# A change to a kernel

A Trainium2 kernel in Tile. Each change is traced through the code before it is run; then its result is given, and at the end why.

## The inputs

From the reference program:

~~~python
D_MODEL = 1024
BATCH = 1
SEQ = 2048
DEPTH = 1
EPS = 1e-6
N_HEADS_ATT = 8
N_KV_HEADS = 2
HEAD_DIM_ATT = 64
GROUP_SIZE = N_HEADS_ATT // N_KV_HEADS
WINDOW = 128
BLOCK = 128
N_HEADS_M = 4
HEAD_DIM_M = 128
CHUNK = 128
CONV_WIDTH = 3
ATT_Q = N_HEADS_ATT * HEAD_DIM_ATT
ATT_KV = N_KV_HEADS * HEAD_DIM_ATT
M_W = N_HEADS_M * HEAD_DIM_M
MIX_WIDTH = ATT_Q + M_W
N_GATES = 4 * N_HEADS_M
IN_SIZES = [ATT_Q, ATT_KV, ATT_KV, M_W, M_W, M_W, M_W, N_GATES]
IN_COLS = int(sum(IN_SIZES))
IN_SPLITS = [int(s) for s in np.cumsum(IN_SIZES)[:-1]]
D_FF = ((8 * D_MODEL // 3 + 255) // 256) * 256
N_MOD = 6
kernel_name = "hymba_style_attn_mlstm_encoder_layer"
_drawn_inputs = setup_inputs
def setup_inputs(seed: int = 0) -> dict:
    key = jax.random.key(seed)
    ks = jax.random.split(key, 20)
    nrm = lambda k, shape, scale: jax.random.normal(k, shape, jnp.float32) * scale
    gain = lambda k, shape: 1.0 + 0.02 * jax.random.normal(k, shape, jnp.float32)
    fb = jnp.linspace(3.0, 6.0, N_HEADS_M, dtype=jnp.float32)
    b_gates = jnp.concatenate([
        nrm(ks[8], (DEPTH, N_HEADS_M), 0.1),
        fb + nrm(ks[9], (DEPTH, N_HEADS_M), 0.1),
        nrm(ks[10], (DEPTH, N_HEADS_M), 0.1),
        fb + nrm(ks[11], (DEPTH, N_HEADS_M), 0.1),
    ], axis=-1)
    return {
        "x": nrm(ks[0], (BATCH, SEQ, D_MODEL), 1.0),
        "c": nrm(ks[1], (BATCH, D_MODEL), 1.0),
        "w_mod": nrm(ks[2], (DEPTH, D_MODEL, N_MOD * D_MODEL), D_MODEL ** -0.5),
        "b_mod": nrm(ks[3], (DEPTH, N_MOD * D_MODEL), 0.02),
        "g_norm1": gain(ks[4], (DEPTH, D_MODEL)),
        "w_in": nrm(ks[5], (DEPTH, D_MODEL, IN_COLS), D_MODEL ** -0.5),
        "conv_w": nrm(ks[6], (DEPTH, CONV_WIDTH, 2 * M_W), CONV_WIDTH ** -0.5),
        "conv_b": nrm(ks[7], (DEPTH, 2 * M_W), 0.02),
        "b_gates": b_gates,
        "sink": nrm(ks[12], (DEPTH, N_HEADS_ATT), 0.5),
        "g_attn_out": gain(ks[13], (DEPTH, ATT_Q)),
        "g_mlstm_out": gain(ks[14], (DEPTH, M_W)),
        "w_out": nrm(ks[15], (DEPTH, MIX_WIDTH, D_MODEL), MIX_WIDTH ** -0.5),
        "g_norm2": gain(ks[16], (DEPTH, D_MODEL)),
        "w_ffn_in": nrm(ks[17], (DEPTH, D_MODEL, 2 * D_FF), D_MODEL ** -0.5),
        "w_ffn_out": nrm(ks[18], (DEPTH, D_FF, D_MODEL), D_FF ** -0.5),
        "g_final": gain(ks[19], (D_MODEL,)),
    }
def setup_inputs(seed=0):
    import zlib
    import numpy as np
    out = dict(_drawn_inputs(seed))
    spreads = {}
    factors = {'g_norm1': 6.535,
     'conv_b': 200.0,
     'sink': 8.0,
     'g_attn_out': 63.798,
     'g_mlstm_out': 100.645,
     'g_norm2': 13.715,
     'g_final': 22.283}
    for name, (base, spread) in spreads.items():
        noise = np.random.default_rng([zlib.crc32(name.encode()), seed]).standard_normal(out[name].shape)
        drawn = base * np.exp(spread * noise) if base else spread * noise
        out[name] = __import__('jax').numpy.asarray(drawn.astype(out[name].dtype))
    for name, factor in factors.items():
        out[name] = (out[name] * factor).astype(out[name].dtype)
    return out
~~~

## The kernel

This version passes the check below. Parts that the changes do not touch are left out, as marked.

~~~python
import math
from collections import deque
from contextlib import ExitStack
from itertools import chain, islice
import concourse.bass as bass
import concourse.tile as tile
from concourse import mybir
from concourse.masks import make_identity
from concourse._compat import with_exitstack
F32 = mybir.dt.float32
F32R = mybir.dt.float32r
BF16 = mybir.dt.bfloat16
# ... lines 13 to 18 left out
P = 128
T = 2048
D = 1024
# ... lines 22 to 35 left out
):
# ... lines 37 to 77 left out
    def rsqrt(pl, v, n, d, tag, bufs=2):
# ... lines 79 to 87 left out
        for _ in range(3):
# ... lines 89 to 96 left out
    def beat(k=1):
# ... lines 98 to 101 left out
        for _, f, args in sorted(due, key=lambda e: e[0]):
# ... lines 103 to 116 left out
    def split(src, hi, lo):
        act.activation(hi, src, AF.Copy)
        dve.tensor_tensor(lo, src, hi.bitcast(F32), SUB)
# ... lines 120 to 193 left out
    def cols_steps(c0):
# ... lines 195 to 200 left out
        hi = pl.tile([P, D], F32R, tag=f"w{i}h", name="whi", bufs=1)
        lo = pl.tile([P, D], F32R, tag=f"w{i}l", name="wlo", bufs=1)
        act.activation(hi, r, AF.Copy)
        for u in range(4):
            q = slice(u * 256, (u + 1) * 256)
            pool.tensor_tensor(lo[:, q], r[:, q], hi[:, q].bitcast(F32), SUB)
            yield v(hi), v(lo)
    def proj_cols(c0):
        *_, w = cols_steps(c0)
# ... lines 210 to 221 left out
    s1 = xs.enter_context(tc.tile_pool(name="sx", bufs=2, side="left", reuse_waits="tile"))
    with tc.tile_pool(name="sw", bufs=2, side="right", reuse_waits="tile") as sw:
# ... lines 224 to 228 left out
        rows = [s1.tile([n, P], F32, name="rows", bufs=1) for n in (N_A, N_B)]
        sp.dma_start(c8, c.rearrange("o (a b) -> (o a) b", b=P))
        for src, o, n in ((g_norm1, O_G1, 8), (b_mod, O_BM, 48)):
            act.dma_start(rows[0][o:o + n, :], src.rearrange("o (a b) -> (o a) b", b=P))
# ... lines 233 to 250 left out
        def columns_of(z, o, n):
            ps = bank("ad"[z], "colps")
            pe.transpose(ps[:, :n], rows[z], ident[:n, :n])
# ... lines 254 to 297 left out
        def mod_row(m):
            for z in range(2):
# ... lines 300 to 313 left out
                hi = sw.tile([P, 512], F32R, tag="macch", name="macch", bufs=1)
                lo = sw.tile([P, 512], F32R, tag="maccl", name="maccl", bufs=1)
                split(acc, hi, lo)
                yield True
                ps = bank("c", "modrow")
                pe.matmul(ps, ones_r, hi, start=True, stop=False)
                pe.matmul(ps, ones_r, lo, start=False, stop=True)
# ... lines 321 to 344 left out
        for src, o, n in ((g_norm2, O_G2, 8), (conv_b, O_CB, 8), (conv_w[0], O_CW, 24), (g_attn_out, O_GA, 4), (g_mlstm_out, O_GM, 4)):
            sp.dma_start(rows[1][o - N_A:o - N_A + n, :], src.rearrange("o (a b) -> (o a) b", b=P))
# ... lines 347 to 394 left out
        acc = [s1.tile([P, 512], F32, tag="macc", name="macc") for _ in range(2)]
# ... lines 396 to 416 left out
        ssq1, ssq2 = (s1.tile([P, 4], F32, tag="ssq", name="ssq") for _ in range(2))
# ... lines 418 to 457 left out
        for n in range(NB):
# ... lines 459 to 467 left out
            for i in range(4):
# ... lines 469 to 479 left out
                for j, _ in enumerate(nat_mm(n, i, pa, pv, range(6 if tt < 3 else 0, KT))):
# ... lines 481 to 512 left out
    def conv_tile(j, h):
# ... lines 514 to 517 left out
        prev = None
# ... lines 519 to 521 left out
        def finish(a, n, at):
            t = s2.tile([P, 512], F32, tag="ctanh", name="ctanh")
            put_soon(at, act.activation, t, a, AF.Tanh)
            put_soon(at + 4, dve.scalar_tensor_tensor, a, t, 1.0, a, ADD, MUL)
            put_soon(at + 9, sp.dma_start, qk_d[j, h, n], a)
        for n in range(NB):
# ... lines 528 to 532 left out
            if prev is not None:
                act.activation(prev[:, 511:512], edge[:, 2 * n:2 * n + 1], AF.Identity, bias=prev[:, 511:512], scale=w2)
                act.activation(a[:, 0:1], edge[:, 2 * n - 1:2 * n], AF.Identity, bias=a[:, 0:1], scale=w0)
            put_soon(7, sides, a, ps)
            if prev is not None:
                put_soon(9, finish, prev, n - 1, 1)
            prev = a
        put_soon(15, finish, prev, NB - 1, 1)
    def qk_att(pl, tags, j):
        w = next_cols()
        for n in range(NB):
# ... lines 544 to 546 left out
            hi = pl.tile([P, 512], F32R, tag=tags[0][0], name="qhi", bufs=tags[0][1])
            lo = pl.tile([P, 512], F32R, tag=tags[1][0], name="qlo", bufs=tags[1][1])
            s = 0.125 if j < 4 else 1.0
            act.activation(hi, ps, AF.Copy, scale=s)
            put_soon(6, dve.scalar_tensor_tensor, lo, ps, s, hi.bitcast(F32), MUL, SUB)
            at = 8
            for i in range(2):
                rs = slice(i * 64, (i + 1) * 64)
                for y, t in enumerate((hi, lo)):
                    for z in range(1 if j < 4 else 2):
                        o = qst_d[2 * j + i, y * 64:(y + 1) * 64, ts] if j < 4 else kst_d[i, y, z * 64:(z + 1) * 64, ts]
                        at += 2
                        put_soon(at, sp.dma_start, o, t[rs].bitcast(F32))
    oslots = deque()
    def o_tiles(heads, blocks, ws_):
        if not ws_:
            ws_.extend(proj_cols(C_OM + h * P) for h in heads)
        for n in blocks:
            for h, w in zip(heads, ws_):
# ... lines 566 to 740 left out
    class Unit:
# ... lines 742 to 770 left out
        def transpose(self, i):
# ... lines 772 to 776 left out
            hi = s3.tile([P, 512], F32R, tag="apth", name="apth", bufs=3)
            lo = s3.tile([P, 512], F32R, tag="aptl", name="aptl", bufs=3)
            split(tp, hi, lo)
            self.pt.append((hi, lo))
        def values(self, i):
# ... lines 782 to 785 left out
            hi, lo = self.pt[i]
            pe.matmul(self.o, self.v[:, i, :], hi, start=(i == 0), stop=False)
            pe.matmul(self.o, self.v[:, i, :], lo, start=False, stop=(i == self.nk - 1))
            if i == self.nk - 1:
                t = s3.tile([64, 512], F32, tag="at", name="at")
# ... lines 791 to 891 left out
    def w_out_load(c_, k):
        r = [s2.tile([P, 2, 256], F32, tag="mqk", name=t, bufs=4) for t in ("bx", "by")]
        for t, k_ in zip(r, (k, k + 4)):
# ... lines 895 to 902 left out
    def w_out_ops():
# ... lines 904 to 908 left out
        for n, (c_, k) in enumerate(at_):
            at = 30 + 24 * n + 10 * (n > 3)
            cs = slice(c_ * 256, (c_ + 1) * 256)
            yield at + 3
            bx, by = ready.popleft()
            pool.tensor_tensor(bx, bx, gb[c_], MUL)
            yield at + 6
            pool.tensor_tensor(by, by, gb[c_], MUL)
            yield at + 8
            for o in out_:
                sp.dma_start(*o)
            yield at + 11
# ... lines 921 to 927 left out
            yield at + 19
# ... lines 929 to 931 left out
        yield at + 34
# ... lines 933 to 971 left out
    for _ in range(6):
# ... lines 973 to 980 left out
    s3 = s3s.enter_context(tc.tile_pool(name="s3", bufs=2, side="right", reuse_waits="tile"))
# ... lines 982 to 1002 left out
    wo = []
    def start_wo(u):
        hl = [[big(4 * u + 2 * z + i, "wo") for i in range(2)] for z in range(2)]
        wo.append(hl)
        for i in range(2):
            sp.dma_start(hl[1][i].bitcast(F32), wo_d[u, 2 * i:2 * i + 2].rearrange("k p t -> p k t"))
    def finish_wo(u):
        for hi, lo in zip(*wo[u]):
            act.activation(hi, lo.bitcast(F32), AF.Copy)
            dve.tensor_tensor(lo, lo.bitcast(F32), hi.bitcast(F32), SUB)
    class Pair:
# ... lines 1014 to 1027 left out
        def square(self, i, sq):
            act.activation(sq, self.a[:, i], AF.Square)
            pool.tensor_tensor(sq[:, 0:2], sq[:, 0:2], sq[:, 2:4], ADD)
            pool.tensor_tensor(sq[:, 0], sq[:, 0], sq[:, 1], ADD)
# ... lines 1032 to 1053 left out
        def hi(self):
# ... lines 1055 to 1058 left out
        def lo(self):
            t = self.ops[self.u]
            dve.tensor_tensor(t[:, 1, :], self.f, t[:, 0, :].bitcast(F32), SUB)
        def both(self):
            self.hi()
            self.lo()
    def columns(ps, i, sq):
        pe.matmul(ps[:, i:i + 1], sq[:, 0], ones[:, 0:1], start=True, stop=True)
# ... lines 1067 to 1089 left out
    nxt = Pair(0)
    chain0 = first_pair(nxt)
    order = [(bi, kv) for kv in range(KV) for bi in range(NT)]
    ahead = deque(att_loads(*o) for o in order[:2])
    pull(36)
    u1 = u2 = None
    for s_ in range(len(order) + 2):
        if s_ + 2 == NT:
            for g in second:
                finish_fill(g)
            beat(1 << 20)
        u0 = None
        if s_ < len(order):
            u0 = Unit(*ahead.popleft())
        for g in range(4):
            if u0:
                u0.score(g)
            pull(1)
            if u2 and g < 3:
                u2.values(g)
        if s_ + 2 < len(order):
            ahead.append(att_loads(*order[s_ + 2]))
        if u0:
            u0.normalize(s_ in (0, len(order) - 1))
        pull(1)
        for i in range(3):
            if u1:
                u1.transpose(i)
            pull(1 if i == 0 or i == 2 and s_ % 2 else 2)
        u2, u1 = u1, u0
        if s_ > 20:
            next(chain0, None)
    assert next(chain0, None) is None and len(wo) == 2
    finish_wo(0)
    finish_wo(1)
    s3s.close()
    mx = mxs.enter_context(tc.tile_pool(name="mx", bufs=2, side="right", reuse_waits="tile"))
    mring = deque([(mx, "m0"), (mx, "m1")] + [(wp, f"w{i}{z}") for i in (1, 0) for z in "hl"]
                  + [(hp, f"big{i}") for i in range(28, 32)])
    oslots.append((mx, "ms2"))
    def mring_tile(name):
        pl, tag = mring[0]
        mring.rotate(-1)
        return pl.tile([P, 2, 512], F32R, tag=tag, name=name, bufs=1)
    def load_xr(tt):
        xr = mx.tile([P, D], F32, tag="xr", name="xr", bufs=5)
        sp.dma_start(xr, x[tt * P:(tt + 1) * P, :])
        return xr
    def ms2():
        return mx.tile([P, 512], F32, tag="ms2", name="ms2", bufs=1)
    def diag():
        return mx.tile([P, 2, P], F32, tag="dg", name="dg")
    def out_proj(pr, xr, after):
        M0, M1 = slice(0, 512), slice(512, 1024)
        b1, b2, b5 = bank("g", "ops"), bank("c", "ops"), bank("a", "ops")
        for u, (ps, first, i, m) in enumerate(((b1, True, 0, M0), (b2, True, 0, M0), (b1, False, 0, M1), (b5, True, 1, M1),
                                               (b1, False, 1, M1), (b5, False, 0, M1), (b1, False, 1, M0))):
            w, (hi, lo) = pr.ops[u], wo[u]
            for k in range(4):
                ks = slice(k * P, (k + 1) * P)
                mm3(ps, w[:, 0, ks], w[:, 1, ks], hi[k // 2][:, k % 2, :], lo[k // 2][:, k % 2, :],
                    first and k == 0, k == 3, True)
                if k == 3:
                    dve.tensor_tensor(xr[i][:, m], xr[i][:, m], ps, ADD)
                    if u > 4:
                        i = u - 5
                        sp.dma_start(x1_d[(pr.tt + i) * P:(pr.tt + i + 1) * P, :], xr[i])
                    after(u)
                yield True
    rest = ExitStack()
    rest.enter_context(tc.manual_schedule(engines={getattr(mybir.EngineType, e) for e in ("DVE", "Activation", "Pool", "SP")}))
    w1 = w0s.enter_context(tc.tile_pool(name="w1", bufs=2, side="left", reuse_waits="tile"))
    nx2, nx3 = Pair(1), Pair(2)
    nx2.load_a()
    nx2.load_m()
    nx2.load_gate()
    xr = [load_xr(nxt.tt)]
    ps = bank("a", "aps")
    for i in range(2):
        pe.matmul(ps[:, i:i + 1], nxt.t[:, 2 + i], ones[:, 0:1], start=True, stop=True)
# ... lines 1170 to 1175 stand in the diff
        start_wo(u)
    pull(10)
    nxt.scale()
    nxt.sums(nxt.t.rearrange("p k t -> p (k t)"))
    nxt.both()
    nxt.both()
    nxt.s1()
    nxt.s4()
    pull(28)
    ps = bank("a", "aps")
    for i in range(2):
        columns(ps, i, sq[:, i])
    nx2.diagonal(rsqrt(mx, ps[:, :2], 2, 512, "ar"), diag())
    finish_wo(2)
    finish_fill(lasts[2])
    for u in (4, 5):
        start_wo(u)
    xr.append(load_xr(nxt.tt + 1))
    nx3.load_a()
    finish_wo(3)
    pull(26)
    for _ in range(2):
        nxt.both()
    finish_wo(4)
    while fill:
        pull()
    start_wo(6)
    OPS = ("B11", "B21", "T2", "T1", "T3", "B22", "T4")
    class Rows:
        def __init__(self, p, xr):
            self.xr, self.z, self.cs = xr, p // 2, slice(p % 2 * 256, p % 2 * 256 + 256)
            self.ssq = xd.tile([P, 2], F32, tag="ssq", name="ssq")
            self.t, self.n = [], 0
        def square(self, i):
            jk = xd.tile([P, D], BF16, tag="junk", name="junk", bufs=1)
            act.activation(jk, self.xr[i], AF.Square, accum_out=self.ssq[:, i:i + 1])
        def scale(self, r):
            for i in range(2):
                act.activation(self.xr[i], self.xr[i], AF.Copy, scale=r[:, i:i + 1])
        def new(self):
            return xd.tile([P, 512], F32, tag="n2", name="n2", bufs=9)
        def ops(self, u, k):
            return hop_d[0, OPS.index(u), k:k + 2, :, self.cs].rearrange("k p t -> p k t")
        def put(self, u, k, t):
            sp.dma_start(self.ops(u, k), t.rearrange("p (k t) -> p k t", k=2))
        def turn(self, k):
            t = self.new()
            ps = bank("bd"[self.n % 2], "trn")
            self.n += 1
            for j in range(4):
                pe.transpose(ps[:, j * P:(j + 1) * P], self.xr[j % 2][:, (k + j // 2) * P:(k + j // 2 + 1) * P], ident)
            for j in range(2):
                act.activation(t[:, j * 256:j * 256 + 256], ps[:, j * 256:j * 256 + 256], AF.Identity,
                               bias=mod[:, 3, k + j:k + j + 1], scale=gs2[:, k + j:k + j + 1])
            return t
        def step(self, i):
            if self.z == 0:
                if i in (16, 18, 20, 22):
                    self.t.append(self.turn(i - 16))
                if i in (20, 22, 24, 26):
                    g = i // 2 - 10
                    self.put(("B11", "B21")[g // 2], g % 2 * 2, self.t[g])
                return
            if i == 8:
                for g in (0, 2):
                    for u in ("B11", "B21"):
                        t = self.new()
                        sp.dma_start(t.rearrange("p (k t) -> p k t", k=2), self.ops(u, g))
                        self.t.append(t)
            g = 2 * (i > 20)
            if i in (16, 21):
                self.b12 = self.turn(g)
            if i in (18, 23):
                self.b22 = self.turn(g + 4)
            if i in (20, 25):
                g = 2 * (i > 20)
                b11, b12, b22 = self.t[g], self.b12, self.b22
                t3 = wp.tile([P, 512], F32, tag="oth", name="n3", bufs=1) if g else self.new()
                dve.tensor_tensor(t3, b22, b12, SUB)
                dve.tensor_tensor(b12, b12, b11, SUB)
# ... lines 1256 to 1258 left out
                if g:
                    put_off.append(lambda: pool.tensor_tensor(t4, t4, b11, SUB))
                    put_off.append(lambda: self.put("T4", g, t4))
# ... lines 1262 to 1267 left out
    def norm2(hh, z, tags, lead):
        n = BO[2 * hh + z]
        xt = [pools["ff"].tile([P, D], F32, tag="xt", name="x1t", bufs=4) for _ in range(4)]
# ... lines 1271 to 1273 left out
        new = lambda: xp.tile([P, 512], F32, tag="n2", name="n2", bufs=5)
        for _ in range(lead):
# ... lines 1276 to 1291 left out
                yield True
                sp.dma_start(op["B11" if k < 4 else "B21"][k % 4], t)
        else:
            for k in range(4):
                b11, b21, b12, b22, t3 = (new() for _ in range(5))
                sp.dma_start(b11, op["B11"][k])
                sp.dma_start(b21, op["B21"][k])
                turned(b12, xt, k, tags[0], gs2, mod[:, 3, :])
                yield True
                turned(b22, xt, k + 4, tags[1], gs2, mod[:, 3, :])
                yield True
                dve.tensor_tensor(t3, b22, b12, SUB)
                dve.tensor_tensor(b12, b12, b11, SUB)
                dve.tensor_tensor(b11, b22, b12, SUB)
                yield True
                dve.tensor_tensor(b21, b21, b11, SUB)
                for o, t in (("B22", b22), ("T3", t3), ("T1", b12), ("T2", b11)):
                    sp.dma_start(op[o][k], t)
                yield True
                sp.dma_start(op["T4"][k], b21)
    def refill_ops(hh):
        hls = []
        def start(u):
            hls.append([[big(4 * u + 2 * z + i, OPS[u]) for i in range(2)] for z in range(2)])
            for i in range(2):
                sp.dma_start(hls[u][1][i].bitcast(F32), hop_d[hh, u, 2 * i:2 * i + 2].rearrange("k p t -> p k t"))
        def finish(u):
            for hi, lo in zip(*hls[u]):
                act.activation(hi, lo.bitcast(F32), AF.Copy)
                dve.tensor_tensor(lo, lo.bitcast(F32), hi.bitcast(F32), SUB)
        return hls, finish, start
    ring = deque([("big", f"big{i}") for i in range(28, 32)] + [("w", f"w{i}{z}") for i in (1, 0) for z in "hl"]
                 + [("xp", f"r{i}") for i in range(4)])
    pools = {"w": wp, "big": hp}
    def ring_tile(name, shape=(P, 2, 512)):
        pl, tag = ring[0]
        ring.rotate(-1)
        return pools[pl].tile(list(shape), F32R, tag=tag, name=name, bufs=1)
    def load_raw(j):
        v = lambda t: t.rearrange("p (k c) -> p k c", c=P)
        g = wp.tile([P, D], F32, tag="wraw", name="graw", bufs=1)
        a21 = wp.tile([P, 512], F32, tag="oth", name="A21", bufs=1)
        cg, cu = (slice(o + j * P, o + (j + 1) * P) for o in (0, DFF))
        sp.dma_start(v(g), w_ffn_in[:, cg].rearrange("(k p) c -> p k c", p=P))
        sp.dma_start(v(a21), w_ffn_in[0:512, cu].rearrange("(k p) c -> p k c", p=P))
        return (g, a21) if "ff" not in pools and j else (g, a21, load_a22(j))
    def load_a22(j):
        a22 = (pools["ff"].tile([P, 512], F32, tag="tm", name="A22r", bufs=2) if "ff" in pools else
               xd.tile([P, 512], F32, tag="n2", name="A22r", bufs=9))
        sp.dma_start(a22.rearrange("p (k c) -> p k c", c=P),
                     w_ffn_in[512:1024, DFF + j * P:DFF + (j + 1) * P].rearrange("(k p) c -> p k c", p=P))
        return a22
    def weights(raw, early=False, add=pool):
        g, a21, a22 = raw
        a11, a12 = g[:, :512], g[:, 512:]
        ws_ = {}
        def part(n, f):
            t = ws_[n] = ring_tile(n)
            act.activation(t[:, 0, :], f, AF.Copy)
            dve.tensor_tensor(t[:, 1, :], f, t[:, 0, :].bitcast(F32), SUB)
        f1, f2 = (xd.tile([P, 512], F32, tag="n2", name="sf", bufs=9) if early else
                  pools["ff"].tile([P, 512], F32, tag="sf", name="sf", bufs=2) for _ in range(2))
        add.tensor_tensor(f1, a21, a22, ADD)
        add.tensor_tensor(f2, f1, a11, SUB)
        part("A11", a11)
        yield True
        part("A12", a12)
        add.tensor_tensor(a21, a11, a21, SUB)
        yield True
        add.tensor_tensor(a12, a12, f2, SUB)
        part("S2", f2)
        yield True
        part("S1", f1)
        yield True
        part("S3", a21)
        yield True
        part("S4", a12)
        yield True
        part("A22", a22)
        yield [ws_[n] for n in ("A11", "A12", "S2", "S1", "S3", "S4", "A22")]
# ... lines 1372 to 1382 stand in the diff
            def after(u):
                if u == 6:
                    raws.append(load_raw(KH))
                refill(u)
                if u > 2:
                    finish_op(u - 3)
            first_w = weights(first_raw, True)
        fill.append(out_proj(cur, xr0, after))
        for i in range(28):
            if i == 0 and p:
                xr0.append(load_xr(cur.tt + 1))
            if i == 0 and nx2:
                nx2.load_m()
            if i == 12 and nx2:
                nx2.load_gate()
            if i == 9 and nxt:
                xr = [load_xr(nxt.tt)]
            if i == 19:
                nx3 = Pair(p + 3) if p + 3 < NPR else None
                if nx3:
                    nx3.load_a()
            if i == 8 and p == NPR - 2:
                first_raw = load_raw(0)
            pull(1)
            if p == 0:
# ... lines 1408 to 1424 stand in the diff
                    ps = bank("a", "aps")
                    for j in range(2):
                        columns(ps, j, sq[j])
            if put_off and i in (0, 5):
# ... lines 1429 to 1441 stand in the diff
            if nxt:
                if i == 11:
                    nxt.gate()
                if i == 12:
# ... lines 1446 to 1452 stand in the diff
                    prev.scale(r[:, 2:4])
                prev.step(i)
            if p < 4 and i == 25:
                rows = Rows(p, xr0)
                rows.square(0)
            if p == NPR - 1 and i in FIRST:
                nxt_w = next(first_w)
        while fill:
            pull()
    xds.close()
    mxs.close()
    xp = ctx.enter_context(tc.tile_pool(name="xp", bufs=2, side="left", reuse_waits="tile"))
    with tc.tile_pool(name="ff", bufs=1, side="right", reuse_waits="tile") as ff:
        NJ = DFF // P
        def ot(name, shape=(P, 512), dt=F32):
            return ff.tile(list(shape), dt, tag="ot", name=name, bufs=6)
        AOP = {o: i for i, o in enumerate(("A11", "A12", "S4", "A22", "S1", "S2", "S3"))}
        kept = {}
        late = []
        def stores():
            for d, t in late:
                sp.dma_start(d, t)
            late.clear()
        def pair(hh, j, ws_, hop, after=lambda u: None, then=lambda u: None, turn=False):
            add = dve if turn else pool
            def prod(u, ps, first=False):
                w, (hi, lo) = ws_[u], hop[u]
                for k in range(4):
                    ks = slice(k * P, (k + 1) * P)
                    mm3(ps, w[:, 0, ks], w[:, 1, ks], hi[k // 2][:, k % 2, :], lo[k // 2][:, k % 2, :],
                        first and k == 0, k == 3, True)
                after(u)
            def store(o, t):
                late.append((a_d[AOP[o], j % KH, :, hh, :], t))
            half = j // KH
            ps1, ps2, ps5 = bank("g", "fp"), bank("c", "fp"), bank("a", "fp")
            prod(0, ps1, True)
            if not turn:
                stores()
            s1_ = ot("s1")
            act.activation(s1_, ps1, AF.Copy)
            then(0)
            prod(1, ps2, True)
            stores()
            g0, t0, u2, c5, u3 = (ot(n) for n in ("g0", "t0", "u2", "c5", "u3"))
            dve.tensor_tensor(g0, ps2, s1_, ADD)
            then(1)
            prod(2, ps1)
            act.activation(u2, ps1, AF.Copy)
            act.activation(t0, g0, AF.Tanh, scale=0.5)
            dve.scalar_tensor_tensor(g0, t0, 1.0, g0, ADD, MUL)
            then(2)
            prod(3, ps5, True)
            act.activation(c5, ps5, AF.Copy)
            then(3)
            prod(4, ps1)
            act.activation(u3, ps1, AF.Copy)
            add.tensor_tensor(c5, c5, u3, ADD)
            then(4)
            prod(5, ps5)
            dve.tensor_tensor(u2, ps5, u2, ADD)
            act.activation(t0, u2, AF.Tanh, scale=0.5)
            dve.scalar_tensor_tensor(u2, t0, 1.0, u2, ADD, MUL)
            then(5)
            prod(6, ps1)
            a0, a1 = u3, c5
            if not kept:
                a0, a1 = (ff.tile([P, 512], F32, tag=f"ka{i}", name=f"ka{i}", bufs=1) for i in range(2))
            add.tensor_tensor(a1, c5, u2, MUL)
            dve.tensor_tensor(a0, ps1, g0, MUL)
            store(("A11", "A12")[half], a0)
            if half:
                store("A22", a1)
            if half == 0:
                add.tensor_tensor(u2, a0, a1, SUB)
                store("S3", u2)
            then(6)
            if not kept:
                kept[half] = a0, a1
                return
# ... lines 1533 to 1544 left out
        def gate2():
            row = lambda n, dt=F32: ff.tile([P, D], dt, tag="xt", name=n, bufs=4)
            wr, acc, br = [row("wmod") for _ in range(2)], row("macc"), row("brow")
# ... lines 1548 to 1560 left out
            hi, lo = row("macch", F32R), row("maccl", F32R)
            split(acc, hi, lo)
            yield True
            for z in range(2):
                ps, zs = bank("bd"[z], "modrow"), slice(z * 512, (z + 1) * 512)
                pe.matmul(ps, ones_r, hi[:, zs], start=True, stop=False)
                pe.matmul(ps, ones_r, lo[:, zs], start=False, stop=True)
# ... lines 1568 to 1576 left out
        for n, (hh, j) in enumerate(units[:-1]):
# ... lines 1578 to 1583 left out
            def beside(u):
# ... lines 1585 to 1597 left out
                for _ in range(STEPS[u]):
# ... lines 1599 to 1631 left out
        def load_w2(b, k):
            if b < 2:
                if k < 2:
                    t = xp.tile([P, 512], F32, tag="n2", name="w2n", bufs=5)
# ... lines 1636 to 1709 left out
        def root(v0, v1):
# ... lines 1711 to 1716 left out
            for _ in range(3):
# ... lines 1718 to 1735 left out
        sq0 = [xp.tile([P, 2], F32, tag="fssq0", name="fssq0", bufs=8) for _ in range(8)]
# ... lines 1737 to 1739 left out
        def row0_half(i, m, ps):
            z = ra[i][:, M[m]]
            dve.tensor_tensor(z, z, ps, ADD)
            square(ra[i], m, sq0[i][:, m:m + 1])
        def evac(u, i, ps):
# ... lines 1745 to 1754 left out
            elif u == "S4":
                row0_half(i, 1, ps)
                dve.tensor_tensor(sq0[i][:, 1:2], sq0[i][:, 1:2], deps, ADD)
                pool.tensor_tensor(a[:, M[1]], a[:, M[1]], gfb[1], MUL)
            else:
                row0_half(i, 0, ps)
                tt = TO[8 * (i // 4) + i % 4]
                r = root(sq0[i][:, 0:1], sq0[i][:, 1:2])
# ... lines 1763 to 1829 left out
~~~

## The check

Each version is built for the chip and then run in the instruction-level simulator with its race detector on. The run must end, and the outputs must be finite and agree with the reference within bounds. A version can fail by a data race, a semaphore race, a deadlock, NaN or inf, wrong values, a read of memory that it has not written, or a refusal by the build. The simulator fills memory that was never written with NaN and refuses most reads of bytes that still belong to an earlier tile. Tile gives a tile its slot at its first write; tiles of one tag take their slots in the order in which the code first writes them, while other ready work may be reordered; a deadlock over slots is found when the kernel is built. The race detector takes semaphore waits and drains, with what follows from them, as order. Queue order serves between TensorE's matmuls and transposes, except in the row-tile case below; on another engine it does not order a compute instruction's write after an earlier compute instruction's read, whatever the distance. It also counts as data races, when nothing orders them, two engines on one PSUM bank and 32-partition quadrant, reads included; two matmuls from different row tiles of one tiling mode into one bank and quadrant; and two Pool instructions in which different Q7 cores both read or both write the same 16 partitions, the cores being counted from each operand's start partition. A wait on an engine's compute instruction covers its earlier compute instructions. Most reads of SBUF or PSUM bytes last written under another tensor's name are refused, padding included.

## Change 1, to the kernel above

~~~diff
--- before.py
+++ after.py
@@ -1170,6 +1170,7 @@
     nxt.diagonal(rsqrt(w0, ps[:, :2], 2, 512, "ar", 1), nxt.t[:, 0:2])
     finish_fill(lasts[1])
     sq = w1.tile([P, 2, 4, P], F32, tag="msq", name="msq", bufs=1)
+    sq0 = [sq[:, i] for i in range(2)]
     for i in range(2):
         nx2.square(i, sq[:, i])
     for u in (2, 3):
@@ -1372,11 +1373,12 @@
     NPR, KH, raws, put_off = NT // 2, DFF // P // 2, [], []
     xds = ExitStack()
     HI, LO = (5, 12, 17, 19, 21, 23, 25), (5, 13, 18, 20, 22, 24, 26)
+    HI0, LO0 = (5, 18, 21, 22, 24, 26, 27), (5, 20, 21, 23, 25, 26, 27)
     FIRST = (1, 2, 5, 8, 16, 20, 24)
     rows = None
     for p in range(NPR):
         cur, nxt, nx2, xr0 = nxt, nx2, nx3, xr
-        prev, rows, at = rows, None, 8 + int(bool(put_off)) if p else 20
+        prev, rows, at = rows, None, 8 + int(bool(put_off))
         after = lambda u: None
         if p == NPR - 1:
             hop, finish_op, refill = refill_ops(0)
@@ -1408,17 +1410,18 @@
                 if i in (6, 14):
                     for hi, lo in zip(*wo[5 + i // 14]):
                         act.activation(hi, lo.bitcast(F32), AF.Copy)
-                if i in (8, 16):
-                    for hi, lo in zip(*wo[4 + i // 8]):
+                if i in (8, 20):
+                    for hi, lo in zip(*wo[5 + i // 20]):
                         dve.tensor_tensor(lo, lo.bitcast(F32), hi.bitcast(F32), SUB)
-                if i in (3, 12, 13):
+                if i in (3, 12, 16):
                     cur.both()
-                if i == 14:
+                if i == 24:
                     w0s.close()
                     xd = xds.enter_context(tc.tile_pool(name="xd", bufs=2, side="left", reuse_waits="tile"))
             if nx2:
-                if i == (1 if p else 15):
-                    sq = [xd.tile([P, 512], F32, tag="n2", name="msq", bufs=9).rearrange("p (k t) -> p k t", k=4) for _ in range(2)]
+                if i == 1:
+                    sq = ([xd.tile([P, 512], F32, tag="n2", name="msq", bufs=9).rearrange("p (k t) -> p k t", k=4) for _ in range(2)]
+                          if p else sq0)
                     for j in range(2):
                         nx2.square(j, sq[j])
                 if i == at:
@@ -1429,13 +1432,13 @@
                 put_off.pop(0)()
             if prev and i == 2:
                 prev.square(1)
-            if nxt and i == (1 if p else 4):
+            if nxt and i == (3 if p == 1 else 1 if p else 4):
                 nxt.scale()
-            if nxt and i in HI:
+            if nxt and i in (HI if p else HI0):
                 nxt.hi()
-            if nxt and i in LO:
+            if nxt and i in (LO if p else LO0):
                 nxt.lo()
-            if nx2 and i == at + 1:
+            if nx2 and i == (at + 1 if p else 21):
                 parts = [(ps[:, :2], 2, 512)] + ([(prev.ssq, 2, D)] if prev else [])
                 r = rsqrt(mx, parts, 2 * len(parts), None, f"ar{len(parts)}")
                 nx2.diagonal(r, diag())
@@ -1446,7 +1449,7 @@
                     nxt.sums(ms2())
                 if i == 15:
                     nxt.s1()
-                if i == 16:
+                if i == (16 if p else 21):
                     nxt.s4()
             if prev:
                 if i == 11:
~~~

### Trace

1. The hunks, in order.
 - Hunk 1 names `sq0`, two `[P, 4, P]` views of the `msq` tile in pool `w1` (bufs=1).
 - Hunk 2 adds `HI0`, `LO0`; `at` for p=0 falls from 20 to 8.
 - Hunk 3 moves, for p=0, the `wo[6]` subtraction from i=16 to 20, the third `cur.both()` from 13 to 16, and `w0s.close()` with the opening of `xd` from 14 to 24. The squares move from i=15 in `xd` tiles to i=1 in `sq0`.
 - Hunk 4 moves `nxt.scale()` for p=1 from 1 to 3, gives p=0 the new `hi`/`lo` steps, and keeps p=0's `rsqrt`/`diagonal` at 21 now that `at` is 8.
 - Hunk 5 moves p=0's `nxt.s4()` from 16 to 21.

2. Index of the `wo` finish. `if i in (8, 20)` with `wo[5 + i // 20]` gives 5 at i=8 and 6 at i=20. The ACT copies use `5 + i // 14`: 5 at i=6, 6 at i=14. So each `hi` is made before its `lo`. `out_proj` yields once per k, so u starts at pull i=4u: `wo[5]` is first read at 20, `wo[6]` at 24. `pull(1)` at i=20 reads `wo[5]` only. The index and the order hold.

3. `cur.ops`. Four `both()` calls stand before the loop; i=3, 12, 16 make operands 4, 5, 6. `pr.ops[u]` is read at pulls 16, 20, 24. Each entry exists and is written earlier in program order.

4. Does `sq0` hold what `columns` reads? At p=0 `nx2` is Pair(2). `nx3.load_a()` stands before the loop, so its `a` is loaded in program order before `act.activation(sq, self.a[:, i], AF.Square)` at i=1. The shape `[P, 4, P]` matches `sq[:, 0:2]` and `sq[:, 2:4]`. The same name `sq` writes and reads the bytes; the second ACT write follows the PE reads of Pair(1)'s columns, a write after read within one tile that the dependency tracker sees. `columns` at i=8 is the last reader, and `w1` closes at 24.

5. Could the Pair(2) load wait for Pair(0), whose last `both()` is now at 16, while ACT at i=1 waits for that load? Pair(0) is built before `mx` is opened, and its `t` serves as `sums` scratch where later pairs take `ms2()`. The passing code closes `w0s` at 14, one step after the last `cur.both()`, which fits Pair(0) living in `w0`. The body of `load_a` is left out, so this is an inference, not a closed fact.

6. Bank "a". The new `ps` is first written at i=8 and last read by `rsqrt` at 21. `b5` is first written at u=3 (i=12), read by DVE at 15 and again at 23. With one buffer, `b5` would wait for `rsqrt`, which sits behind the i=15 add on DVE: a deadlock. How many buffers has the tag? The definition of `bank` is left out, but the old order settles it: `b5` lived from 12 to 23, and `ps` was written at 20 and read at 21, before DVE's add at 23. One buffer would have deadlocked there too. So there are at least two, and two are needed now. No other printed line takes bank "a" between 8 and 21: `turn` uses "b" and "d" and does not run at p=0.

7. PSUM hazards in that bank. The two `columns` matmuls are each start/stop groups on different columns. The PSUM page of the Trainium skill states that `first_mm` clears bits, not data, so column 0 survives column 1's start. `ps` and `b5` are separate live tiles, hence separate banks. The variable `ps` is not rebound between 8 and 21.

8. Operand order for Pair(1). The `hi`/`lo` times are 5/5, 18/20, 21/21, 22/23, 24/25, 26/26, 27/27. Each `lo` runs before the next `hi`, and at equal i the `hi` branch stands first, so `self.ops[self.u]` stays paired. All seven exist before p=1.

9. Do `sums` (12), `s1` (15) and `s4` (21) overwrite an operand not yet split? From the Winograd order, u=1 is A12, u=2 S2, u=3 S1, u=4 S3, u=5 S4, u=6 A22. A12 is now split at 18 and 20, later than `s1` at 15. Previously `sums` at 12 already preceded A12's `lo` at 13, so `sums` leaves A12 intact. `s1` runs before `s4` in both versions, and S4 = A12 − S2 needs A12, so `s1` cannot have destroyed it. `s4` at 21 follows `lo` at 20 and precedes S4's `hi` at 26. The bodies are left out, but those orders agree.

10. The `mring`, ten places. cur0–4 take 0–4, nxt0 (i=5) 5, cur5 (12) 6, cur6 (16) 7, nxt1 (18) 8, nxt2 (21) 9, nxt3 (22) 0, nxt4 (24) 1, nxt5 (26) 2, nxt6 (27) 3. Places 0–3 were last read by PE at pulls 3, 7, 11, 15. In p=1 the next `hi` at i=5 takes 4, read last at pull 19 of p=0; at 12 it takes 5, read at pulls 0–3 of p=1. At 17 and 19 places 6 and 7 are cur5 and cur6 of p=0, finished. No wait points forward.

11. Early use of `xd`. It opens at 24; its first printed user at p=0 is `Rows(p, xr0)` at 25, whose `ssq` and `junk` come from it. The msq users of `xd` at i=1 run only for p≥1. The last printed uses of `w0`/`w1` data are the `columns` at 8 and, if step 5 holds, `cur.both()` at 16, both before the close. No left pool opens between 14 and 24, so the space picture does not change.

12. The `dg` tag has two buffers: Pair(1)'s is read by `scale` at i=4, Pair(2)'s is written at 21 and read by `scale` at p=1, i=3, before `hi` at 5. Pair(3)'s at p=1, i=9 reuses Pair(1)'s slot. `load_a` of Pair(3) at 19 may wait on SP until Pair(1) ends at 27; the printed steps 20–27 need no later SP transfer. `ms2` of p=0 is read through 25 and next taken at p=1, i=12.

13. Weighing. No printed line yields a fault. The riskiest new access is the bank "a" tile held from 8 to 21 across `b5`; the old overlap of `ps` at 20–21 with `b5`'s `(b5, False, 0, M1)` add at 23 closes it by requiring two buffers. What remains is the unseen `Pair` body, where a slot wait that closes a cycle would show as a deadlock. The forecast is a pass.

Verdict before the run: it passes the check (chance of passing: 84 in 100).

### Result

The version passed the check.

## Why change 1 passed

A near version read memory that it had not written, or went out of bounds:

~~~text
RuntimeError: Attempt to read data for sbuf tensor mA12_10414 (id: 1893) accessed memory that's potentially conflicting with
  - hT3_1180 (line 123, id: 182)
~~~

From that version to this one:

~~~diff
--- before.py
+++ after.py
@@ -1374,5 +1374,5 @@
     xds = ExitStack()
     HI, LO = (5, 12, 17, 19, 21, 23, 25), (5, 13, 18, 20, 22, 24, 26)
-    HI0, LO0 = (5, 18, 19, 21, 23, 25, 26), (5, 20, 21, 23, 25, 26, 27)
+    HI0, LO0 = (5, 18, 21, 22, 24, 26, 27), (5, 20, 21, 23, 25, 26, 27)
     FIRST = (1, 2, 5, 8, 16, 20, 24)
     rows = None
~~~

The riskiest place is the pairing of `nxt.hi()` and `nxt.lo()` at p=0. `lo()` takes its operand from `t = self.ops[self.u]`, so it splits whichever operand is current. It must therefore run before the next `hi()`.

The passing tuples give 5/5, 18/20, 21/21, 22/23, 24/25, 26/26, 27/27. At equal i the `hi` branch stands first, so each operand gets its low half.

The near version has `hi` at 5, 18, 19, 21, 23, 25, 26 and `lo` at 5, 20, 21, 23, 25, 26, 27. The body of `hi()` is left out, but `both()` calls only `hi()` and `lo()`, successive `both()` calls make successive operands, and the printed `lo()` leaves `self.u` alone. So `hi()` must advance it, and the `hi` at 19 makes the next operand current before the `lo` at 20. The seven `lo` calls then reach operand 6 twice, and operand 1 is skipped.

The message names `mA12`, which fits operand 1. Its half `t[:, 1, :]` was never written, so the slot still held bytes of `hT3_1180`. The likely reader is the low operand `w[:, 1, ks]` in `out_proj`; the message does not name the instruction. The rule, a read of bytes last written under another tensor's name, comes from the check and the message.

On a chip. No chip run of this version is shown, and a pass in the simulator leaves that open.

The trace in hindsight. The forecast was right. Step 8 decided it: "Each `lo` runs before the next `hi`" is exactly what the near version breaks. The final step nevertheless ranked bank "a" as the riskiest access, and that was not where the near version failed.

Steps 5 and 9 rest on the left-out `Pair` bodies, and step 12 on the same for the reach of `ms2`; step 11 depends on step 5. Step 6 infers two buffers from old timing. The pass settles these doubts for the simulator only. The message supports step 9's reading that u=1 is A12.

To carry over. When a change retimes two lists that call paired methods sharing one current index, as `hi()` and `lo()` share `self.u`, merge the lists in code order and confirm that each second call comes before the next first call.
